# A change to a kernel

A Trainium2 kernel in Tile. Each change is traced through the code before it is run; then its result is given, and at the end why.

## The inputs

From the reference program:

~~~python
D_MODEL = 1024
BATCH = 1
SEQ = 256
DEPTH = 1
N_MEM = 256
D_FF = 2816
NORM_EPS = 1e-6
NEG_INF = -1e30
FORCE_SCORE = 1e4
NSA_HEADS = 8
NSA_GROUPS = 2
NSA_HPG = NSA_HEADS // NSA_GROUPS
NSA_HEAD_DIM = 64
CMP_BLOCK = 32
CMP_STRIDE = 16
CMP_HIDDEN = 256
SEL_BLOCK = 64
SEL_TOPK = 16
WINDOW = 512
WIN_QBLOCK = 128
SEL_QCHUNK = 16
REL_BUCKETS = 32
REL_MAX_DIST = 128
DN_HEADS = 4
DN_HEAD_DIM = 128
DN_CONV = 4
DN_CHUNK = 64
X_HEADS = 4
X_HEAD_DIM = 128
N_BRANCH = 3
NSA_Q = NSA_HEADS * NSA_HEAD_DIM
NSA_KV = NSA_GROUPS * NSA_HEAD_DIM
DN_W = DN_HEADS * DN_HEAD_DIM
X_W = X_HEADS * X_HEAD_DIM
IN_SPLITS = (NSA_Q, 6 * NSA_KV, 3 * NSA_HEADS, 3 * DN_W, DN_HEADS, DN_HEADS, DN_W, X_W)
IN_WIDTH = NSA_Q + 6 * NSA_KV + 3 * NSA_HEADS + 3 * DN_W + 2 * DN_HEADS + DN_W + X_W
DEPTH_2 = 2
D_CONV = D_MODEL // 2
D_POOL = D_MODEL // 2
CONV_K = 31
POOL_WINDOWS = (2, 4, 8, 16)
N_POOL_GROUPS = len(POOL_WINDOWS)
POOL_GROUP = D_POOL // N_POOL_GROUPS
N_BRANCHES = 2
def setup_inputs(seed=0):
    out = dict(first_inputs(seed))
    for name, value in second_inputs(seed + 1).items():
        if name != "x":
            out[name + "_2"] = value
    return out
def setup_inputs(seed=0):
    import zlib
    import numpy as np
    out = dict(_drawn_inputs(seed))
    spreads = {}
    factors = {'ffn1_pre_norm': 2.872,
     'ffn1_post_norm': 4.124,
     'cmp_pos_k': 8.0,
     'dn_out_norm': 3.703,
     'mem_norm': 8.0,
     'mix_post_norm': 4.019,
     'ffn2_pre_norm': 4.852,
     'ffn2_post_norm': 6.469,
     'mixer_norm_g_2': 5.493,
     'b_ada_2': 3.068,
     'conv_b_2': 8.0,
     'conv_ln_g_2': 8.0,
     'conv_ln_b_2': 8.0,
     'b_conv_out_2': 8.0,
     'pool_scale_2': 3.626,
     'ffn_norm_g_2': 3.329,
     'b_router_group_2': 8.0,
     'b_router_expert_2': 8.0}
    for name, (base, spread) in spreads.items():
        noise = np.random.default_rng([zlib.crc32(name.encode()), seed]).standard_normal(out[name].shape)
        drawn = base * np.exp(spread * noise) if base else spread * noise
        out[name] = jnp.asarray(drawn.astype(out[name].dtype))
    for name, factor in factors.items():
        out[name] = (out[name] * factor).astype(out[name].dtype)
    return out
~~~

## The kernel

This version passes the check below. Parts that the changes do not touch are left out, as marked.

~~~python
import ml_dtypes
import numpy as np
from collections import deque
from contextlib import ExitStack
import concourse.bass as bass
import concourse.bacc as bacc
import concourse.tile as tile
from concourse import mybir
from concourse.bass_utils import run_bass_kernel_spmd
F32 = mybir.dt.float32
F32R = mybir.dt.float32r
BF16 = mybir.dt.bfloat16
# ... lines 13 to 16 left out
T = 256
KD = 8
# ... lines 19 to 33 left out
class Packer:
    def __init__(self):
        self.parts = []
        self.off = {}
        self.width = 0
    def add(self, name, arr):
        arr = np.asarray(arr)
        arr = arr.reshape(arr.shape[0], -1)
        if arr.shape[0] < 128:
            arr = np.concatenate([arr, np.zeros((128 - arr.shape[0], arr.shape[1]), np.float32)], 0)
        self.off[name] = (self.width, arr.shape[1])
        self.parts.append(arr)
        self.width += arr.shape[1]
    def array(self):
        return np.ascontiguousarray(np.concatenate(self.parts, 1).astype(np.float32, copy=False))
# ... lines 49 to 66 left out
    same = (i[:, None] // 64) == (i[None, :] // 64)
# ... lines 68 to 92 left out
CAP = 32
MR = 7
W_IN_DN = 1304
def pack(inp):
    I = {n: np.asarray(v) for n, v in inp.items()}
    g = {n: Packer() for n in ("base", "mix", "mixt", "mixb", "l2", "l2b")}
    base, mix = g["base"], g["mix"]
# ... lines 100 to 170 left out
    for l in range(2):
# ... lines 172 to 180 left out
        d[f"ada{l}"] = np.ascontiguousarray(wa.reshape(24, 128, 2048))
# ... lines 182 to 195 left out
class Split:
    def __init__(self, body, raw, hw, eng):
        self.b, self.raw, self.hw, self.eng = body, raw, hw, eng
        self.parts = [None, None]
    def __getitem__(self, i):
        if self.parts[i] is None:
            b, hw = self.b, self.hw
            hi = b.wk.tile([128, 1024], F32R, name="hi", tag="hi", bufs=b.nhl)
            lo = b.wk.tile([128, 1024], F32R, name="lo", tag="lo", bufs=b.nhl)
            src = self.raw[:, i * hw:(i + 1) * hw]
            b.nc.scalar.copy(hi[:, 0:hw], src)
# ... lines 207 to 212 stand in the diff
        nc = tc.nc
        self.es = es
        self.cp = es.enter_context(tc.tile_pool(name="const", bufs=1))
        self.ring = es.enter_context(tc.tile_pool(name="ring", bufs=ring))
        self.seq = deque([self.ring] * ring)
        self.nhl = hl
        self.loeng = nc.vector
        self.keep = es.enter_context(tc.tile_pool(name="keep", bufs=1))
        self.dram = es.enter_context(tc.tile_pool(name="dram", bufs=1, space=bass.MemoryType.DRAM))
        self.tiles = {}
        self.load_consts("base", self.cp)
    def load_consts(self, grp, pool):
        w = sum(x[1] for x in self.off[grp].values())
        t = pool.tile([128, w], self.a["c_" + grp].dtype, name="c_" + grp, bufs=1)
# ... lines 227 to 233 stand in the diff
        self.nw = nw
    def C(self, name, i=None, n=1):
        t = self.tiles[name]
        return t if i is None else t[:, i:i + n]
    S = C
# ... lines 239 to 241 left out
        t = pool.tile([128, 2048], F32, name="raw", tag="raw")
        self.nc.sync.dma_start(t[:, 0:w], ap)
        return t
    def split(self, raw, w=2048, eng=None):
# ... lines 246 to 250 left out
        hi, lo = w[b // 8]
# ... lines 252 to 259 left out
        hi, lo = w
# ... lines 261 to 265 left out
        nc.tensor.matmul(out, lhsT=xh[:, k, tk], rhs=lo[:, c], start=False, stop=False)
        nc.tensor.matmul(out, lhsT=xl[:, k, tk], rhs=hi[:, c], start=False, stop=stop)
    def psw(self, shape, name="w", dt=F32):
        return self.ps.tile(shape, dt, name=name, tag="w", bufs=self.nw)
    def xsplit(self, src, hi, lo):
# ... lines 271 to 295 stand in the diff
            u = self.t1([128, T], "u")
# ... lines 297 to 309 stand in the diff
        self.tiles["half_" + name] = t
        return "half_" + name
    def accs(self):
        return [self.ps.tile([128, 2, T], F32, name=f"acc{i}", tag=f"acc{i}") for i in range(4)]
    def zeros(self, pool):
        zf = pool.tile([128, 1], F32, name="zf", bufs=1)
        self.nc.vector.memset(zf, 0.0)
        self.zr = pool.tile([128, 1], F32R, name="zr", bufs=1)
        self.nc.vector.tensor_copy(self.zr, zf)
    def zero_banks(self, acc):
# ... lines 320 to 343 stand in the diff
            w = self.wslot(a[name + "_gu"][j])
            g = self.psw([128, 2, T], name="gu")
# ... lines 346 to 358 stand in the diff
                if j % 8 == 7:
                    next(side, None)
            if pend is not None:
                down(*pend)
                pend = None
            if j % 2:
                pend = (j // 2, acts)
# ... lines 366 to 376 stand in the diff
    def mem_norm(self, es):
        nc, a = self.nc, self.a
# ... lines 379 to 385 stand in the diff
            u = self.t1([128, T], "u")
            nc.vector.scalar_tensor_tensor(u, m[:, k, :], self.C("mem_norm", k), r, ALU.mult, ALU.mult)
            self.xsplit(u, mh[:, k, :], ml[:, k, :])
        self.memn = (mh, ml)
    def mem_kv(self):
        nc, a = self.nc, self.a
        self.mK = self.b1.tile([128, 4, T], F32, name="mK")
        self.mV = self.b1.tile([128, 2, 512], F32, name="mV")
        for sl in range(2):
            w = self.wslot(a["memk"][sl])
            for i in range(2):
                ps = self.psw([128, T], name="mk")
                self.dense(w, i * KD, self.memn, ps)
                nc.scalar.copy(self.mK[:, sl * 2 + i, :], ps)
        ws = [self.wslot(a["memv"][sl]) for sl in range(2)]
        ps = [self.psw([128, 512], name="mv") for _ in range(2)]
        for k in range(KD):
            for tt in range(2):
                self.mm3t(ps[tt], ws[k // 4][(k % 4) // 2], (k, k % 2), 512, self.memn, tt, k == 0, k == KD - 1)
        for tt in range(2):
            nc.scalar.copy(self.mV[:, tt, :], ps[tt])
# ... lines 407 to 413 stand in the diff
        return self.wk.tile(shape, dt, name=name, tag="m4", bufs=6)
    def m2(self, shape, name, dt=F32):
        return self.wk.tile(shape, dt, name=name, tag="m2", bufs=4)
    def t4(self, shape, name, dt=F32):
        return self.wk.tile(shape, dt, name=name, tag="t4", bufs=self.n4)
    def t2(self, shape, name, dt=F32):
        return self.wk.tile(shape, dt, name=name, tag="t2", bufs=self.n2)
    def t1(self, shape, name, dt=F32):
        return self.wk.tile(shape, dt, name=name, tag="t1", bufs=self.n1)
# ... lines 423 to 438 stand in the diff
            return wk.tile(shape, F32, name=name, bufs=1)
        ws = [self.split(self.load(a["wtok"][s], 1152), 1152) for s in range(2)]
        V = small([128, 2, 256], "V")
        gab = small([128, 2, 32], "gab")
        ps = [self.psw([128, 288], name="tok") for _ in range(2)]
# ... lines 444 to 446 left out
        for tt in range(2):
            nc.vector.tensor_copy(gab[:, tt, :], ps[tt][:, 256:288])
            nc.scalar.copy(V[:, tt, :], ps[tt][:, 0:256])
        th = small([128, 2, 28], "th")
        nc.scalar.activation(th[:, :, 0:24], gab[:, :, 0:24], AF.Tanh, scale=0.5)
        nc.scalar.activation(th[:, :, 24:28], gab[:, :, 28:32], AF.Tanh, scale=0.5)
        sg = small([128, 2, 28], "sgate")
        nc.vector.tensor_scalar(sg, th, 0.5, 0.5, ALU.mult, ALU.add)
        beta = sg[:, :, 24:28]
        z = small([128, 2, 4], "z")
        nc.vector.tensor_tensor(z, gab[:, :, 24:28], C("dtb").unsqueeze(1).to_broadcast([128, 2, 4]), ALU.add)
# ... lines 458 to 501 left out
        ss = self.pc([8, T], "ss8")
        for h in range(8):
            sq = self.t1([128, T], "sq8")
# ... lines 505 to 507 left out
        nc.scalar.activation(r8, ss, AF.Sqrt, bias=C("eps4")[0:8, :], scale=1.0)
# ... lines 509 to 543 left out
        XT, X, MT = [None] * 2, [None] * 2, [None] * 2
# ... lines 545 to 558 left out
            nc.tensor.matmul(pgb, lhsT=C("ones"), rhs=Ald[tt], start=True, stop=True)
# ... lines 560 to 748 left out
        for c in range(4):
            po = self.pn([128, T], "po")
            for tt in range(2):
                nk = (tt + 1) * 128
                P2 = [self.m2([128, 2, 256], "P2") for _ in range(2 if tt else 1)]
                grp = [(b_, g) for b_ in range(2) for g in range(2)]
# ... lines 755 to 780 left out
                nc.vector.tensor_tensor(sm, sm, sg[:, tt, 8:24].rearrange("p (b a c) -> p b a c", b=2, a=2)[:, :, :, c], ALU.mult)
                for b_, g in grp:
# ... lines 783 to 786 left out
                for kt in range(nkt):
                    pT = self.pn([128, 2, 2, 128], "pT")
                    for b_, g in grp:
                        self.tr(pT[:, b_, g, :], Pg[b_][g][:, kt * 128:kt * 128 + 128])
                    t = self.m2([128, 2, 2, 128], "PT")
                    (nc.scalar.copy if kt else nc.vector.tensor_copy)(t, pT)
# ... lines 793 to 796 left out
                PcT = self.e1([15, 2, 128], "PcT")
                nc.scalar.copy(PcT[0:nb], pcT[0:nb])
# ... lines 799 to 806 left out
            self.xsplit(po, nh[:, c, :], nl[:, c, :])
        if dbg:
            dbg("oN", nh.bitcast(F32))
            dbg("oD", dnh.bitcast(F32))
# ... lines 811 to 817 stand in the diff
                nc.tensor.matmul(pl[:, tt, :], lhsT=qm[:, tt * 128:tt * 128 + 128], rhs=self.mK[:, h, :], start=True, stop=True)
            mx = self.wk.tile([128, 2], F32, name="mmx", tag="mmx", bufs=2)
            sm = self.wk.tile([128, 2], F32, name="msm", tag="msm", bufs=2)
            nc.vector.tensor_reduce(mx, pl, AX.X, ALU.max, negate=True)
            nc.vector.tensor_scalar(mx, mx, DN_SCALE, None, ALU.mult)
            P = self.m2([128, 2, 256], "Pm")
            for tt in range(2):
                nc.scalar.activation(P[:, tt, :], pl[:, tt, :], AF.Exp, bias=mx[:, tt:tt + 1], scale=DN_SCALE, accum_out=sm[:, tt:tt + 1])
# ... lines 826 to 837 left out
            self.xsplit(po, mh[:, h, :], ml[:, h, :])
        if dbg:
            dbg("oM", mh.bitcast(F32))
        z4 = self.t4([128, 4, T], "z4")
        pso = self.pc([4, T], "pso")
        for h in range(4):
            sq = self.t1([128, T], "sqo")
            nc.scalar.activation(sq, oT[:, h, :], AF.Square)
            nc.tensor.matmul(pso, lhsT=C("onecol")[:, 7 - h:11 - h], rhs=sq, start=h == 0, stop=h == 3)
        ro = self.t1([4, T], "ro")
        nc.scalar.activation(ro, pso, AF.Sqrt, bias=C("eps")[0:4, :], scale=1.0 / 128)
# ... lines 849 to 866 left out
        def gates(bi):
            G = [self.wk.tile([128, 4, T], F32, name="G", tag="G", bufs=4) for _ in range(2)]
            for c2 in range(4):
                w = self.wslot(a["wbg"][bi * 4 + c2])
                for i in range(2):
                    ps = self.psw([128, T], name="bg")
                    self.dense(w, i * KD, u, ps)
                    nc.scalar.activation(G[c2 // 2][:, (c2 % 2) * 2 + i, :], ps, AF.Tanh, scale=0.5)
            return G
        def branch(n, G, xs):
            for sl in range(2):
                wb = self.wslot(a["wb_" + n][sl])
                for i in range(4):
                    ps = self.psw([128, T], name="br")
# ... lines 881 to 883 left out
                    yield sl, i, t
        G0 = gates(0)
        G2 = gates(2)
        for _ in branch("nsa", G0, (nh, nl)):
# ... lines 888 to 895 left out
        mgh = [self.t4([128, 4, T], "mgh", F32R) for _ in range(2)]
        mgl = [self.t4([128, 4, T], "mgl", F32R) for _ in range(2)]
        for ci in range(KD):
            h_, l_ = mgh[ci // 4][:, ci % 4, :], mgl[ci // 4][:, ci % 4, :]
# ... lines 900 to 905 stand in the diff
            for i in range(2):
# ... lines 907 to 913 stand in the diff
        nc.scalar.activation(ca, C("c"), AF.Silu)
        mod = self.keep.tile([128, 48], F32, name=f"mod{l}")
        for r in range(3):
            acc = self.wk.tile([128, 2048], F32, name="adaacc", tag="adaacc", bufs=1)
            for k in range(KD):
                w = self.load(a[f"ada{l}"][r * KD + k])
                for h in range(2):
                    c = slice(h * 1024, h * 1024 + 1024)
                    if k == 0:
                        nc.vector.tensor_scalar(acc[:, c], w[:, c], ca[:, k:k + 1], None, ALU.mult)
                    else:
                        nc.vector.scalar_tensor_tensor(acc[:, c], w[:, c], ca[:, k:k + 1], acc[:, c], ALU.mult, ALU.add)
                if k < KD - 1:
                    yield
            ps = self.psw([128, 512], "ada")
            for b in range(4):
                nc.tensor.matmul(ps[b * 32:b * 32 + 32], lhsT=C("ones")[:, 0:32], rhs=acc[:, b * 512:b * 512 + 512], start=True, stop=True)
            row = self.wk.tile([128, 512], F32, name="row", tag="row", bufs=1)
            nc.scalar.copy(row, ps)
            pt = self.psw([128, 4, 128], "adat")
            for j in range(4):
                self.tr(pt[:, j, :], row[:, j * 128:j * 128 + 128])
            nc.vector.tensor_copy(mod[:, r * 16:r * 16 + 16].rearrange("p (b j) -> p j b", j=4), pt[:, :, 0:128:32])
            if r == 2:
                nc.vector.tensor_tensor(mod, mod, C(f"b_ada{l}"), ALU.add)
                A = self.keep.tile([128, 16], F32, name=f"modA{l}")
                nc.vector.scalar_tensor_tensor(A[:, 0:8], mod[:, 8:16], 1.0, C(f"mixer_norm_g{l}"), ALU.add, ALU.mult)
                nc.vector.scalar_tensor_tensor(A[:, 8:16], mod[:, 32:40], 1.0, C(f"ffn_norm_g{l}"), ALU.add, ALU.mult)
                self.tiles[f"mod{l}"], self.tiles[f"modA{l}"] = mod, A
            yield
    def extra_ring(self, es, n, name="ringx"):
        p = es.enter_context(self.tc.tile_pool(name=name, bufs=n, reuse_waits="tile"))
        self.seq.extend([p] * n)
        def drop():
# ... lines 948 to 975 stand in the diff
        slots = {}
        def chunk(ci, name, alloc=self.psw):
            if ci // 2 not in slots:
                slots[ci // 2] = self.split(self.pre.pop(ci // 2, None) or self.load(a[f"pin{l}"][ci // 2]))
# ... lines 980 to 984 left out
        acc = self.early.tile([128, 4, T], F32, name="cacc", tag="cacc", bufs=1)
        b2 = self.t1([128, 4], "b2")
        nc.vector.tensor_scalar(b2, C(f"conv_b{l}"), 2.0, None, ALU.mult)
        mu = self.ps.tile([128, T], F32, name="mu", tag="pl")
        def conv():
            for c in range(4):
                nc.vector.tensor_scalar(acc[:, c, :], vp[:, c, 0:T], C(f"conv_w{l}", c * 31), b2[:, c:c + 1], ALU.mult, ALU.add)
                for i in range(1, 31):
                    nc.vector.scalar_tensor_tensor(acc[:, c, :], vp[:, c, i:i + T], C(f"conv_w{l}", c * 31 + i), acc[:, c, :], ALU.mult, ALU.add)
                    if i % 7 == 0:
                        yield
        cv = conv()
        for c in range(4):
            pg = chunk(2 * c, "cg")
            t = self.t1([128, T], "t")
            nc.scalar.activation(t, pg, AF.Tanh, scale=0.5)
# ... lines 1001 to 1004 left out
        for ci in range(16):
            ps = chunk(12 + ci, "gate", self.x4)
            t = self.early.tile([128, T], F32, name="gt", tag="gt", bufs=16)
            nc.scalar.activation(t, ps, AF.Tanh, scale=0.5)
            gt.append(t)
            next(cv, None)
        for _ in cv:
# ... lines 1012 to 1014 left out
        cl = self.early.tile([128, 4, T], F32R, name="cl", bufs=1)
        def norm():
            for c in range(4):
                nc.tensor.matmul(mu, lhsT=C("ones"), rhs=acc[:, c, :], start=c == 0, stop=c == 3)
# ... lines 1019 to 1025 stand in the diff
            yield
            for c in range(4):
                nc.vector.scalar_tensor_tensor(acc[:, c, :], acc[:, c, :], C(f"conv_ln_g{l}", c), r, ALU.mult, ALU.mult)
                nc.scalar.activation(acc[:, c, :], acc[:, c, :], AF.Silu, bias=C(f"conv_ln_b{l}", c))
                self.xsplit(acc[:, c, :], ch[:, c, :], cl[:, c, :])
                yield
        plh = [self.early.tile([128, T], F32R, name="plh", tag="plh", bufs=4) for _ in range(4)]
        pll = [self.early.tile([128, T], F32R, name="pll", tag="pll", bufs=4) for _ in range(4)]
        ln = norm()
        next(ln)
        for g in (3, 2, 1, 0):
# ... lines 1037 to 1039 left out
            nc.scalar.copy(up[:, 16:], ps)
# ... lines 1041 to 1046 left out
            m = self.t1([128, T], "pm")
            nc.gpsimd.tensor_tensor(m[:, 0:16], s[:, 16:32], C("icount")[:, g * 16:g * 16 + 16], ALU.mult)
            nc.gpsimd.tensor_tensor(m[:, 0:16], m[:, 0:16], up[:, 16:32], ALU.subtract)
            nc.vector.scalar_tensor_tensor(m[:, 16:], s[:, 32:], 1.0 / (2 << g), up[:, 32:], ALU.mult, ALU.subtract)
            self.xsplit(m, plh[g], pll[g])
            next(ln, None)
        for _ in ln:
            pass
        self.router_consts(l)
        mh = self.lay.tile([128, KD, T], F32R, name="mh", tag="uh", bufs=1)
# ... lines 1057 to 1060 left out
        for j, ci in enumerate(order):
# ... lines 1062 to 1076 left out
            nc.vector.scalar_tensor_tensor(ml[:, ci, :], g, 0.5, mh[:, ci, :].bitcast(F32), ALU.mult, ALU.subtract)
        rp = self.ps.tile([128, 2, 36], F32, name="rp", tag="pl")
        self.zero(rp.rearrange("p a b -> p (a b)"))
        xt = [[self.x4([128, 4, 128], "xt") for _ in range(2)] for _ in range(2)]
        s4 = self.lay.tile([128, 2, 3], F32, name="s4")
        def sums(n):
            q, c = {3: (0, slice(0, 512)), 6: (1, slice(0, 384)), 7: (2, slice(384, 512))}[n]
            for tt in range(2):
                j = self.early.tile([128, 4, T], F32, name="sqx", tag="cacc", bufs=1).rearrange("p a b -> p (a b)")[:, c]
                nc.scalar.activation(j, xt[tt][n // 4].rearrange("p a b -> p (a b)")[:, c], AF.Square, accum_out=s4[:, tt, q:q + 1])
            if q == 0:
                self.preload(AF.Sqrt, j)
        def route(n):
# ... lines 1090 to 1095 left out
            if n in (3, 6, 7):
                sums(n)
        for sl in range(4):
            w = self.wslot(a[f"pout{l}"][sl])
            for i in range(2):
                n = sl * 2 + i
                ps = self.psw([128, T], "xo")
                for j, k in enumerate(order):
                    self.mm3(ps, w, i * KD + k, (mh, ml), k, j == 0, j == KD - 1)
                nc.vector.scalar_tensor_tensor(x[:, n, :], ps, C(f"mod{l}", 16 + n), x[:, n, :], ALU.mult, ALU.add)
                if n:
# ... lines 1107 to 1115 stand in the diff
        nc.vector.tensor_tensor(self.wra.rearrange("p (k n) -> p k n", n=36), C(f"wr{l}").rearrange("p (k n) -> p k n", n=36),
                                C(f"modA{l}", 8, 8).unsqueeze(2).to_broadcast([128, KD, 36]), ALU.mult)
        ps = self.psw([128, 36], "crow")
        for k in range(KD):
            nc.tensor.matmul(ps, lhsT=C(f"mod{l}", 24 + k).to_broadcast([128, 128]), rhs=C(f"wr{l}")[:, k * 36:k * 36 + 36],
                             start=k == 0, stop=k == KD - 1)
        self.crow = self.lay.tile([128, 36], F32, name="crow")
        nc.vector.tensor_tensor(self.crow, ps, C(f"br{l}"), ALU.add)
    def router(self, rp, xt, s4, l):
        nc, C = self.nc, self.C
        self.uid = 0
        def sm(shape, name=None, dt=F32):
            self.uid += 1
            return self.lay.tile(shape, dt, name=name or f"r{self.uid}")
        def b(v, n):
            return v.unsqueeze(len(v.shape)).to_broadcast(list(v.shape) + [n])
        r = sm([128, 2])
        nc.vector.tensor_reduce(r, s4, AX.X, ALU.add)
        nc.scalar.activation(r, r, AF.Sqrt, bias=C("eps"), scale=1.0 / 1024)
# ... lines 1135 to 1138 left out
        xn = self.lay.tile([128, 2, 1024], F32, name="xn", tag="uh", bufs=1)
        self.xn = [xn[:, tt, :] for tt in range(2)]
        for q in range(2):
            for tt in range(2):
                c = slice(q * 512, q * 512 + 512)
                nc.scalar.activation(self.xn[tt][:, c], xt[tt][q].rearrange("p a b -> p (a b)"), AF.Copy, scale=r[:, tt:tt + 1])
        gl = lg[:, :, 0:4]
        el = lg[:, :, 4:36].rearrange("p t (g j) -> p t g j", g=4)
        def first(v, m, n):
            sh = list(v.shape)
# ... lines 1149 to 1202 left out
        def rest():
            nc.vector.tensor_reduce(pg, eg, AX.X, ALU.add)
            nc.vector.reciprocal(pg, pg)
            e2, w1, w2 = sm([128, 2, 4]), sm([128, 2, 4]), sm([128, 2, 4])
            nc.vector.tensor_tensor(e2, m2, m1, ALU.subtract)
            nc.scalar.activation(e2, e2, AF.Exp)
            nc.vector.tensor_scalar(w1, e2, 1.0, None, ALU.add)
# ... lines 1210 to 1212 left out
            nc.vector.tensor_tensor(w2, w1, e2, ALU.mult)
# ... lines 1214 to 1218 left out
            pcn = self.psw([128, 32], "cnt")
# ... lines 1220 to 1222 left out
            nc.vector.tensor_reduce(cmx, pcn, AX.X, ALU.max)
            self.cmi = self.lay.tile([128, 1], mybir.dt.int32, name="cmi")
            nc.vector.tensor_copy(self.cmi, cmx)
            self.cov = cov
        self.route_rest = rest
# ... lines 1228 to 1248 stand in the diff
            X = []
            for q in range(4):
                ps = self.psw([128, 2, 256], "ga")
                Xq = wk.tile([128, 2, 256], F32, name="Xe", tag="Xe", bufs=4)
                for i in range(2):
                    n = 2 * q + i
                    d = slice(n * 128, n * 128 + 128)
                    for tt in range(2):
                        nc.tensor.matmul(ps[:, i, :], lhsT=self.xn[tt][:, d], rhs=S[tt], start=tt == 0, stop=tt == 1)
                    A, s = C(f"modA{l}", 8 + n), sh[:, n:n + 1]
                    if i:
                        nc.scalar.activation(Xq[:, i, :], ps[:, i, :], AF.Identity, bias=s, scale=A)
# ... lines 1261 to 1270 stand in the diff
                for e in range(NE):
                    ws[e][hf] = self.load(a[f"egu{l}"][NE * p + e, hf])
            pg_ = self.psw([128, 512], "gu")
            for k in range(KD):
                for e in range(NE):
                    nc.tensor.matmul(pg_[e * CAP:e * CAP + CAP], lhsT=X[k // 2][:, k % 2, c0 + e * CAP:c0 + e * CAP + CAP],
# ... lines 1277 to 1279 left out
            pt = self.psw([128, 256 + NE], "sT")
            for tt in range(2):
                Sf = S[tt].rearrange("p e c -> p (e c)")[:, c0:c0 + 128]
                self.tr(pt[:, tt * 128:tt * 128 + 128], Sf)
            for tt in range(2):
                Sf = S[tt].rearrange("p e c -> p (e c)")[:, c0:c0 + 128]
                nc.tensor.matmul(pt[:, 256:256 + NE], lhsT=Sf, rhs=self.cov[:, tt, NE * p:NE * p + NE], start=tt == 0, stop=tt == 1)
            ST = wk.tile([128, T], F32R, name="ST", tag="ST", bufs=2)
            nc.scalar.copy(ST, pt[:, 0:256])
            cw = wk.tile([128, 1], F32, name="cw", tag="cw", bufs=3)
            for e in range(NE):
                nc.vector.tensor_copy(cw[e * CAP:e * CAP + CAP], pt[e * CAP:e * CAP + CAP, 256 + e:257 + e])
            sg = self.t1([128, T], "sg")
            nc.scalar.activation(sg, pg_[:, 0:256], AF.Silu)
            ac = self.t1([128, T], "ac")
            nc.vector.tensor_tensor(ac, sg, pg_[:, 256:512], ALU.mult)
            return ST, cw, ac
        def dn(p, ST, cw, ac):
            wd = [self.load(a[f"edn{l}"][NE * p + e]) for e in range(NE)]
            pt = self.psw([128, 2, 128], "aT")
            for kk in range(2):
                self.tr(pt[:, kk, :], ac[:, kk * 128:kk * 128 + 128])
# ... lines 1302 to 1304 left out
            for hf in range(2):
# ... lines 1306 to 1313 left out
                nc.vector.scalar_tensor_tensor(yl, ps, cw, yh.bitcast(F32), ALU.mult, ALU.subtract)
                yy.append((yh, yl))
            return ST, yy
        def scat(p, ST, yy):
            for n in range(KD):
                o = acc[n // 2][:, n % 2, :]
# ... lines 1320 to 1325 left out
        for p in range(NP):
# ... lines 1327 to 1329 left out
            if p == 0:
                acc = self.accs()
                for t in acc:
# ... lines 1333 to 1337 left out
        for n in range(KD):
            nc.vector.scalar_tensor_tensor(x[:, n, :], acc[n // 2][:, n % 2, :], C(f"mod{l}", 40 + n), x[:, n, :], ALU.mult, ALU.add)
        seq, m = self.seq, self.mring
        self.seq = deque(q for q in seq if q is not m)
        if nxt is not None:
            nxt()
# ... lines 1344 to 1349 stand in the diff
        with self.tc.If(rv > CAP):
            h = [wk.tile([128, 2, T], F32, name="Xe", tag="Xe", bufs=4) for _ in range(4)]
            for n in range(KD):
                ps = self.psw([128, T], "ovt")
                for tt in range(2):
                    d = slice(n * 128, n * 128 + 128)
                    self.tr(ps[:, tt * 128:tt * 128 + 128], self.xn[tt][:, d])
                nc.vector.tensor_scalar(h[n // 2][:, n % 2, :], ps, C(f"modA{l}", 8 + n), C(f"mod{l}", 24 + n), ALU.mult, ALU.add)
            ov = wk.tile([128, 2, 32], F32, name="ov", bufs=1)
            nc.vector.tensor_scalar(ov, self.pos, CAP + 0.5, None, ALU.is_gt)
            nc.vector.tensor_tensor(ov, ov, self.cov, ALU.mult)
            for e in range(32):
                wg = [self.load(a[f"egu{l}"][e, hf]) for hf in range(2)]
                wd = self.load(a[f"edn{l}"][e])
                pr_ = self.psw([128, T], "ovr")
                for tt in range(2):
                    nc.tensor.matmul(pr_[:, tt * 128:tt * 128 + 128], lhsT=ov[:, tt, e:e + 1].to_broadcast([128, 128]),
                                     rhs=C("ident"), start=True, stop=True)
                ro = self.t1([128, T], "ovrow")
                nc.vector.tensor_copy(ro, pr_)
                at = []
                for j in range(2):
                    pu = self.psw([128, 2, T], "ovu")
# ... lines 1373 to 1376 left out
                    sg = self.t1([128, T], "ovs")
                    nc.scalar.activation(sg, pu[:, 0, :], AF.Silu)
                    nc.vector.tensor_tensor(sg, sg, ro, ALU.mult)
                    ac = wk.tile([128, T], F32, name="ova", tag="ova", bufs=2)
                    nc.vector.tensor_tensor(ac, sg, pu[:, 1, :], ALU.mult)
                    at.append(ac)
                for n in range(KD):
                    py = self.psw([128, T], "ovy")
# ... lines 1385 to 1400 stand in the diff
            self.load_consts("l2b", p)
            self.extra_ring(es, extra)
            self.pre = {}
            def prefetch(l, n):
                for i in range(n):
                    self.pre[i] = self.load(self.a[f"pin{l}"][i])
            for l in ls:
# ... lines 1408 to 1432 stand in the diff
    arrays, aps = {}, {}
    for n, arr in d.items():
        arrays[f"in_{n}_dram"] = arr
        aps[n] = nc.dram_tensor(f"in_{n}_dram", arr.shape, mybir.dt.from_np(arr.dtype), kind="ExternalInput").ap()
    out = nc.dram_tensor("out_0_dram", (128, KD, T), F32, kind="ExternalOutput").ap()
    with tile.TileContext(nc, schedule_with_timeline_sim=True) as tc:
        body(tc, aps, off, out)
# ... lines 1440 to 1442 left out
~~~

## The check

Each version is built for the chip and then run in the instruction-level simulator with its race detector on. The run must end, and the outputs must be finite and agree with the reference within bounds. A version can fail by a data race, a semaphore race, a deadlock, NaN or inf, wrong values, a read of memory that it has not written, or a refusal by the build. The simulator fills memory that was never written with NaN and refuses most reads of bytes that still belong to an earlier tile. Tile gives a tile its slot at its first write; tiles of one tag take their slots in the order in which the code first writes them, while other ready work may be reordered; a deadlock over slots is found when the kernel is built.

## Change 1, to the kernel above

~~~diff
--- before.py
+++ after.py
@@ -207,6 +207,22 @@
             self.eng.tensor_tensor(lo[:, 0:hw], src, hi[:, 0:hw].bitcast(F32), ALU.subtract)
             self.parts[i] = (hi, lo)
         return self.parts[i]
+class Sums:
+    def __init__(self, body, n, name, preload=None):
+        self.b, self.n, self.i, self.name, self.pre = body, n, 0, name, preload
+        self.ss = body.psw([128, T], name=name)
+    def add(self, x):
+        b = self.b
+        sq = b.wk.tile([128, T], F32, name="sq", tag="sq", bufs=2) if b.sqs else b.t1([128, T], "sq")
+        b.nc.scalar.activation(sq, x, AF.Square)
+        b.nc.tensor.matmul(self.ss, lhsT=b.C("ones"), rhs=sq, start=self.i == 0, stop=self.i == self.n - 1)
+        self.i += 1
+        if self.i == self.pre:
+            b.preload(AF.Sqrt, sq)
+    def step(self, k, x):
+        self.add(x)
+        if self.i == self.n:
+            self.r = self.b.rsq(self.ss, 1024, self.name + "r")
 class Body:
     def __init__(self, tc, a, off, es, ring=4, hl=3):
         self.tc, self.nc, self.a, self.off = tc, tc.nc, a, off
@@ -227,7 +243,8 @@
         self.nc.scalar.dma_start(t, self.a["c_" + grp])
         for n, (o, ww) in self.off[grp].items():
             self.tiles[n] = t[:, o:o + ww]
-    def phase(self, name, es, n1=6, nw=4):
+    def phase(self, name, es, n1=6, nw=4, sqs=True):
+        self.sqs = sqs
         self.wk = es.enter_context(self.tc.tile_pool(name=name, bufs=2, reuse_waits="tile"))
         self.ps = es.enter_context(self.tc.tile_pool(name=name + "ps", bufs=1, space=PSUM, reuse_waits="tile"))
         self.n1 = n1
@@ -271,25 +288,20 @@
         nc = self.nc
         nc.scalar.copy(hi, src)
         nc.vector.tensor_tensor(lo, src, hi.bitcast(F32), ALU.subtract)
-    def rsq(self, ss_ps, n, name, eps="eps"):
+    def rsq(self, ss_ps, n, name, eps="eps", pool=None):
         nc = self.nc
         s = self.t1([128, T], name + "s")
-        r = self.wk.tile([128, T], F32, name=name, tag="rr", bufs=1)
+        r = (pool or self.keep).tile([128, T], F32, name=name, tag="rr", bufs=1)
         nc.scalar.activation(s, ss_ps, AF.Sqrt, bias=self.C(eps), scale=1.0 / n)
         nc.vector.reciprocal(r, s)
         return r
     def sumsq(self, chunks, name):
+        st = Sums(self, len(chunks), name)
+        for c in chunks:
+            st.add(c)
+        return st.ss
+    def normed(self, x, gain, r):
         nc = self.nc
-        ss = self.psw([128, T], name=name)
-        n = len(chunks)
-        for k, c in enumerate(chunks):
-            sq = self.t1([128, T], "sq")
-            nc.scalar.activation(sq, c, AF.Square)
-            nc.tensor.matmul(ss, lhsT=self.C("ones"), rhs=sq, start=k == 0, stop=k == n - 1)
-        return ss
-    def normed(self, x, gain, name):
-        nc = self.nc
-        r = self.rsq(self.sumsq([x[:, k, :] for k in range(KD)], name + "ss"), 1024, name + "r")
         uh = self.b1.tile([128, KD, T], F32R, name="uh", tag="uh")
         ul = self.b1.tile([128, KD, T], F32R, name="ul", tag="ul")
         for k in range(KD):
@@ -297,13 +309,26 @@
             nc.vector.scalar_tensor_tensor(u, x[:, k, :], self.S(gain, k), r, ALU.mult, ALU.mult)
             self.xsplit(u, uh[:, k, :], ul[:, k, :])
         return uh, ul
-    def postnorm(self, x, h, gain, name):
+    def scaled(self, gain):
         nc = self.nc
-        r = self.rsq(self.sumsq(h, name + "ss"), 1024, name + "r")
+        uh = self.b1.tile([128, KD, T], F32R, name="uh", tag="uh")
+        ul = self.b1.tile([128, KD, T], F32R, name="ul", tag="ul")
+        def step(k, x):
+            nc.scalar.activation(uh[:, k, :], x, AF.Copy, scale=self.S(gain, k))
+            nc.vector.scalar_tensor_tensor(ul[:, k, :], x, self.S(gain, k), uh[:, k, :].bitcast(F32), ALU.mult, ALU.subtract)
+        return (uh, ul), step
+    def postnorm(self, x, h, ss, gain, name, steps=()):
+        nc = self.nc
+        r = self.rsq(ss, 1024, name + "r")
         for k in range(KD):
             t = self.t1([128, T], "t")
             nc.vector.scalar_tensor_tensor(t, h[k], self.S(gain, k), r, ALU.mult, ALU.mult)
             (nc.vector if k % 3 == 2 else nc.gpsimd).tensor_tensor(x[:, k, :], t, x[:, k, :], ALU.add)
+            for f in steps:
+                f(k, x[:, k, :])
+    def preload(self, func, dep):
+        d = self.wk.tile([128, 1], F32, name="pre", tag="pre", bufs=2)
+        self.nc.scalar.activation(d, dep[:, 0:1], func)
     def half(self, name):
         t = self.keep.tile([128, KD], F32, name="half_" + name)
         self.nc.vector.tensor_scalar(t, self.C(name), 0.5, None, ALU.mult)
@@ -320,24 +345,30 @@
         self.zeros(self.wk)
         for t in acc:
             self.zero(t.rearrange("p a b -> p (a b)"))
-    def ffn(self, x, name, side=None, extra=8):
+    def ffn(self, x, name, u, r, steps, side=None, extra=8):
         with ExitStack() as es:
             self.extra_ring(es, extra)
             self.phase(name, es)
-            self.ffn_body(x, name, side)
-    def ffn_body(self, x, name, side, mid=None):
+            return self.ffn_body(x, name, u, r, steps, side)
+    def ffn_body(self, x, name, u, r, steps, side, mid=None):
         nc, a = self.nc, self.a
-        u = self.normed(x, name + "_pre_norm", name + "p")
         acc = self.accs()
         NH = a[name + "_gu"].shape[0]
         self.zero_banks(acc)
-        def down(jj, acts):
+        gain = self.half(name + "_post_norm")
+        def down(jj, acts, st=None):
             w = self.wslot(a[name + "_dn"][jj])
             for n in range(KD):
                 for i in range(2):
                     j = 2 * jj + i
                     out = acc[n // 2][:, n % 2, :]
                     self.mm3(out, w, i * KD + n, acts[i], 0, False, j == NH - 1 and n % 2 == 1)
+                if st and n % 2 and n > 1:
+                    for i in range(2):
+                        st.add(acc[n // 2 - 1][:, i, :])
+            if st:
+                for i in range(2):
+                    st.add(acc[KD // 2 - 1][:, i, :])
         pend = None
         acts = []
         for j in range(NH):
@@ -346,13 +377,16 @@
             for half in range(2):
                 for k in range(KD):
                     self.mm3(g[:, half, :], w, half * KD + k, u, k, k == 0, k == KD - 1)
+            gr = self.wk.tile([128, 2, T], F32, name="gr", tag="gr", bufs=2)
+            nc.vector.tensor_tensor(gr, g, r.unsqueeze(1).to_broadcast([128, 2, T]), ALU.mult)
             sg = self.t1([128, T], "sg")
-            nc.scalar.activation(sg, g[:, 0, :], AF.Silu)
+            nc.scalar.activation(sg, gr[:, 0, :], AF.Silu)
             ac = self.t1([128, T], "ac")
-            nc.vector.tensor_tensor(ac, sg, g[:, 1, :], ALU.mult)
+            nc.gpsimd.tensor_tensor(ac, sg, gr[:, 1, :], ALU.mult)
             ah = self.wk.tile([128, 1, T], F32R, name="ah", tag="ah", bufs=5)
             al = self.wk.tile([128, 1, T], F32R, name="al", tag="al", bufs=5)
-            self.xsplit(ac, ah[:, 0, :], al[:, 0, :])
+            nc.scalar.copy(ah[:, 0, :], ac)
+            nc.gpsimd.tensor_tensor(al[:, 0, :], ac, ah[:, 0, :].bitcast(F32), ALU.subtract)
             acts.append((ah, al))
             if side is not None:
                 next(side, None)
@@ -366,11 +400,12 @@
                 acts = []
             if j == 3 and mid:
                 mid()
-        down(*pend)
         for _ in side or ():
             pass
+        st = Sums(self, KD, name + "qss", preload=2)
+        down(*pend, st)
         h = [acc[n // 2][:, n % 2, :] for n in range(KD)]
-        self.postnorm(x, h, self.half(name + "_post_norm"), name + "q")
+        self.postnorm(x, h, st.ss, gain, name + "q", steps())
     def dense(self, w, b0, x, out, kn=KD):
         for k in range(kn):
             self.mm3(out, w, b0 + k, x, k, k == 0, k == kn - 1)
@@ -379,7 +414,7 @@
         p = es.enter_context(self.tc.tile_pool(name="memx", bufs=1, reuse_waits="tile"))
         m = p.tile([128, KD, T], F32, name="memx")
         nc.scalar.dma_start(m, a["memT"])
-        r = self.rsq(self.sumsq([m[:, k, :] for k in range(KD)], "mss"), 1024, "mr")
+        r = self.rsq(self.sumsq([m[:, k, :] for k in range(KD)], "mss"), 1024, "mr", pool=p)
         mh = p.tile([128, KD, T], F32R, name="mh")
         ml = p.tile([128, KD, T], F32R, name="ml")
         for k in range(KD):
@@ -407,7 +442,7 @@
     def pc(self, shape, name, dt=F32):
         return self.ps.tile(shape, dt, name=name, tag="c", bufs=3)
     def e1(self, shape, name, dt=F32):
-        return self.wk.tile(shape, dt, name=name, tag="e1", bufs=3)
+        return self.wk.tile(shape, dt, name=name, tag="e1", bufs=2)
     def pn(self, shape, name, dt=F32):
         return self.ps.tile(shape, dt, name=name, tag="n", bufs=2)
     def m4(self, shape, name, dt=F32):
@@ -423,16 +458,16 @@
     def tr(self, out, in_, ident=None):
         n = in_.shape[0]
         self.nc.tensor.transpose(out, in_, self.C("ident")[0:n, 0:n])
-    def mixer(self, x, dbg=None):
+    def mixer(self, x, r, steps, dbg=None):
         with ExitStack() as es:
             self.phase("mixer", es, nw=3)
             self.load_consts("mix", self.wk)
             self.load_consts("mixb", self.wk)
             self.n4, self.n2, self.n1 = 8, 7, 3
-            self.mixer_body(x, dbg)
-    def mixer_body(self, x, dbg):
+            self.mixer_body(x, r, steps, dbg)
+    def mixer_body(self, x, r, steps, dbg):
         nc, a, C = self.nc, self.a, self.C
-        u = self.normed(x, "mix_pre_norm", "mp")
+        u = self.normed(x, "mix_pre_norm", r)
         uh, ul = u
         wk = self.wk
         def small(shape, name):
@@ -811,7 +846,7 @@
         mh, ml = self.m4([128, 4, T], "mh", F32R), self.m4([128, 4, T], "ml", F32R)
         for h in range(4):
             ps = wchunk(22 + h, "mq")
-            qm = self.wk.tile([128, T], F32, name="qm", tag="qm", bufs=3)
+            qm = self.wk.tile([128, T], F32, name="qm", tag="qm", bufs=2)
             nc.scalar.copy(qm, ps)
             pl = self.pn([128, 2, 256], "plm")
             for tt in range(2):
@@ -900,6 +935,7 @@
             nc.scalar.mul(h_, mg[ci], 0.5)
             nc.vector.scalar_tensor_tensor(l_, mg[ci], 0.5, h_.bitcast(F32), ALU.mult, ALU.subtract)
         hs = []
+        st = Sums(self, KD, "mqss", preload=2)
         for sl in range(4):
             w = self.wslot(a["wout"][sl])
             ps = (self.pc if sl < 2 else self.pn)([128, 2, T], "ho")
@@ -907,7 +943,11 @@
                 for k in range(KD):
                     self.mm3(ps[:, i, :], w, i * KD + k, (mgh[k // 4], mgl[k // 4]), k % 4, k == 0, k == KD - 1)
                 hs.append(ps[:, i, :])
-        self.postnorm(x, hs, "mix_post_norm", "mq")
+                if len(hs) > 2:
+                    st.add(hs[len(hs) - 3])
+        st.add(hs[-2])
+        st.add(hs[-1])
+        self.postnorm(x, hs, st.ss, "mix_post_norm", "mq", steps())
     def ada(self, l):
         nc, a, C = self.nc, self.a, self.C
         ca = self.keep.tile([128, KD], F32, name=f"ca{l}")
@@ -948,28 +988,23 @@
             self.seq = deque(q for q in self.seq if q is not p)
         es.callback(drop)
         return p
-    def modnorm(self, x, l, which):
-        nc, C = self.nc, self.C
-        r = self.rsq(self.sumsq([x[:, k, :] for k in range(KD)], "nss"), 1024, "nr")
-        sh = C(f"mod{l}")[:, which * 24:which * 24 + 8]
-        for k in range(KD):
-            u = self.t1([128, T], "u")
-            nc.vector.scalar_tensor_tensor(u, x[:, k, :], C(f"modA{l}", which * 8 + k), r, ALU.mult, ALU.mult)
-            yield k, u, sh[:, k:k + 1]
-    def mixer2(self, x, l, dbg=None):
+    def mixer2(self, x, l, r, dbg=None):
         with ExitStack() as es:
             self.early = es.enter_context(self.tc.tile_pool(name=f"l{l}early", bufs=2, reuse_waits="tile"))
-            self.phase(f"l{l}mix", es, n1=6, nw=3)
+            self.phase(f"l{l}mix", es, n1=4, nw=3)
             self.loeng = self.nc.gpsimd
-            self.mixer2_body(x, l, dbg)
+            self.mixer2_body(x, l, r, dbg)
             self.loeng = self.nc.vector
     def x4(self, shape, name):
         return self.ps.tile(shape, F32, name=name, tag="x4", bufs=4)
-    def mixer2_body(self, x, l, dbg):
+    def mixer2_body(self, x, l, r, dbg):
         nc, a, C, wk = self.nc, self.a, self.C, self.wk
         uh = self.lay.tile([128, KD, T], F32R, name="uh", tag="uh", bufs=1)
         ul = wk.tile([128, KD, T], F32R, name="ul", tag="ul", bufs=1)
-        for k, z, sh in self.modnorm(x, l, 0):
+        for k in range(KD):
+            z = self.t1([128, T], "u")
+            nc.vector.scalar_tensor_tensor(z, x[:, k, :], C(f"modA{l}", k), r, ALU.mult, ALU.mult)
+            sh = C(f"mod{l}", k)
             nc.scalar.activation(uh[:, k, :], z, AF.Identity, bias=sh)
             nc.vector.scalar_tensor_tensor(ul[:, k, :], z, sh, uh[:, k, :].bitcast(F32), ALU.add, ALU.subtract)
         u = (uh, ul)
@@ -1019,7 +1054,7 @@
             ss = self.psw([128, T], "vss")
             for c in range(4):
                 nc.vector.scalar_tensor_tensor(acc[:, c, :], mu, -1.0 / 512, acc[:, c, :], ALU.mult, ALU.add)
-                sq = self.t1([128, T], "sq")
+                sq = wk.tile([128, T], F32, name="sq", tag="sq", bufs=2)
                 nc.scalar.activation(sq, acc[:, c, :], AF.Square)
                 nc.tensor.matmul(ss, lhsT=C("ones"), rhs=sq, start=c == 0, stop=c == 3)
             r = self.rsq(ss, 512, "lr", "eps4")
@@ -1107,9 +1142,6 @@
                     route(n - 1)
         route(KD - 1)
         self.router(rp, xt, s4, l)
-    def preload(self, func, dep):
-        d = self.wk.tile([128, 1], F32, name="pre", tag="pre", bufs=2)
-        self.nc.scalar.activation(d, dep[:, 0:1], func)
     def router_consts(self, l):
         nc, C = self.nc, self.C
         self.wra = self.lay.tile([128, KD * 36], F32, name="wra")
@@ -1228,21 +1260,21 @@
     def zero(self, ap):
         self.nc.tensor.matmul(ap, lhsT=self.zr.to_broadcast([128, 128]), rhs=self.zr.to_broadcast([128, ap.shape[1]]), start=True, stop=False)
     def onehots(self, b):
-        S = [self.lay.tile([128, 8, CAP], F32, name="S", tag="S", bufs=4) for _ in range(2)]
+        S = [self.lay.tile([128, 8, CAP], F32, name="S", tag="S", bufs=3) for _ in range(2)]
         for tt in range(2):
             self.nc.vector.tensor_tensor(S[tt], self.pos[:, tt, 8 * b:8 * b + 8].unsqueeze(2).to_broadcast([128, 8, CAP]),
                                          self.C("iota1").unsqueeze(1).to_broadcast([128, 8, CAP]), ALU.is_equal)
         return S
-    def moe(self, x, l, nxt=None):
+    def moe(self, x, l, nxt, st):
         with ExitStack() as es:
             self.mring = self.extra_ring(es, MR, "ringm")
-            self.phase(f"l{l}moe", es, n1=3)
-            self.moe_body(x, l, nxt)
-    def moe_body(self, x, l, nxt):
+            self.phase(f"l{l}moe", es, n1=3, sqs=False)
+            return self.moe_body(x, l, nxt, st)
+    def moe_body(self, x, l, nxt, st):
         nc, a, C, wk = self.nc, self.a, self.C, self.wk
         pos = self.pos
         sh = C(f"mod{l}")[:, 24:32]
-        st = {}
+        grp = {}
         NE = 128 // CAP
         def gather(b):
             S = self.onehots(b) if b else self.S0
@@ -1261,10 +1293,10 @@
                     else:
                         nc.vector.tensor_scalar(Xq[:, i, :], ps[:, i, :], A, s, ALU.mult, ALU.add)
                 X.append(Xq)
-            st[b] = (S, X)
+            grp[b] = (S, X)
         def up(p):
             b = p // 2
-            S, X = st[b]
+            S, X = grp[b]
             c0 = (p % 2) * 128
             ws = [[None, None] for _ in range(NE)]
             for hf in range(2):
@@ -1344,6 +1376,12 @@
         rest, self.seq = self.seq, deque([m] * MR)
         self.overflow(x, l)
         self.seq = rest
+        st = self.sums("lss")
+        for k in range(KD):
+            st.step(k, x[:, k, :])
+        return st.r
+    def sums(self, name):
+        return Sums(self, KD, name)
     def overflow(self, x, l):
         nc, a, C, wk = self.nc, self.a, self.C, self.wk
         rv = nc.values_load(self.cmi[0:1, 0:1], min_val=0, max_val=512)
@@ -1385,16 +1423,15 @@
                     for j in range(2):
                         nc.tensor.matmul(py, lhsT=wd[:, j * 1024 + n * 128:j * 1024 + n * 128 + 128], rhs=at[j], start=j == 0, stop=j == 1)
                     nc.vector.scalar_tensor_tensor(x[:, n, :], py, C(f"mod{l}", 40 + n), x[:, n, :], ALU.mult, ALU.add)
-    def final(self, x, out):
+    def final(self, x, r, out):
         nc, C = self.nc, self.C
         with ExitStack() as es:
             self.phase("final", es)
-            r = self.rsq(self.sumsq([x[:, k, :] for k in range(KD)], "fss"), 1024, "fr")
-            o = self.wk.tile([128, KD, T], F32, name="fo", bufs=1)
             for k in range(KD):
-                nc.vector.scalar_tensor_tensor(o[:, k, :], x[:, k, :], C("final", k), r, ALU.mult, ALU.mult)
-            nc.sync.dma_start(out, o)
-    def layers(self, x, ls=(0, 1), extra=8):
+                o = self.t1([128, T], "fo")
+                nc.vector.scalar_tensor_tensor(o, x[:, k, :], C("final", k), r, ALU.mult, ALU.mult)
+                nc.sync.dma_start(out[:, k, :], o)
+    def layers(self, x, r, ls=(0, 1), extra=8):
         with ExitStack() as es:
             p = es.enter_context(self.tc.tile_pool(name="l2c", bufs=1, reuse_waits="tile"))
             self.load_consts("l2", p)
@@ -1408,25 +1445,38 @@
                 with ExitStack() as e2:
                     self.lay = e2.enter_context(self.tc.tile_pool(name=f"lay{l}", bufs=1, reuse_waits="tile"))
                     self.zeros(self.lay)
-                    self.mixer2(x, l)
-                    self.moe(x, l, (lambda: prefetch(l + 1, 6)) if l + 1 in ls else None)
+                    self.mixer2(x, l, r)
+                    r = self.moe(x, l, (lambda: prefetch(l + 1, 6)) if l + 1 in ls else None, None)
+            return r
 def body(tc, a, off, out):
     nc = tc.nc
     with ExitStack() as es:
         B = Body(tc, a, off, es)
         x = B.keep.tile([128, KD, T], F32, name="x")
-        nc.scalar.dma_start(x, a["xT"])
+        for k in range(0, KD, 2):
+            nc.scalar.dma_start(x[:, k:k + 2, :], a["xT"][:, k:k + 2, :])
+        def to_ffn(name):
+            B.u, f = B.scaled(name + "_pre_norm")
+            B.st = B.sums(name + "p")
+            return f, B.st.step
+        def to_next():
+            B.st = B.sums("nss")
+            return (B.st.step,)
         with ExitStack() as e1:
             B.b1 = e1.enter_context(tc.tile_pool(name="b1", bufs=1))
             with ExitStack() as e2:
                 B.extra_ring(e2, 6)
                 B.phase("ffn1", e2)
-                B.ffn_body(x, "ffn1", B.ada(0), lambda: B.mem_norm(e2))
+                steps = to_ffn("ffn1")
+                for k in range(KD):
+                    for f in steps:
+                        f(k, x[:, k, :])
+                B.ffn_body(x, "ffn1", B.u, B.st.r, to_next, B.ada(0), lambda: B.mem_norm(e2))
                 B.mem_kv()
-            B.mixer(x)
-            B.ffn(x, "ffn2", B.ada(1))
-        B.layers(x)
-        B.final(x, out)
+            B.mixer(x, B.st.r, lambda: to_ffn("ffn2"))
+            B.ffn(x, "ffn2", B.u, B.st.r, to_next, B.ada(1))
+        r = B.layers(x, B.st.r)
+        B.final(x, r, out)
 def kernel(**inputs):
     d, off = pack(inputs)
     nc = bacc.Bacc("TRN2", target_bir_lowering=False, num_devices=1)
~~~

### Trace

1. Hunks in order.
   - `Sums`: a PSUM tile of tag `w`, squares in tag `sq` (2 slots) or `t1`, optional `preload`, and `step`, which ends in `rsq`.
   - `phase`: flag `sqs`.
   - `rsq`: result moves from `wk` to `keep`, tag `rr`, one slot, or to a given pool.
   - `sumsq`, `normed`, `scaled`, `postnorm`: the sum is passed in and per-chunk `steps` run.
   - `ffn_body`: unnormalised `u`, `gr` scaled by `r` (tag `gr`, 2 slots), GpSimd product and low part, sums inside the last `down`.
   - `mem_norm`: `pool=p`. `e1` 3 to 2, `qm` 3 to 2.
   - Mixer: sums among the `wout` chunks.
   - `mixer2`: `n1` 6 to 4, `modnorm` inlined, own `sq`.
   - `moe`: `S` 4 to 3, `st` becomes `grp`, trailing sums. `final` stores per chunk. `body` chains `r`, and x is loaded in four parts.

2. Does the single `rr` slot in `keep` deadlock? Order of writers: ffn1p, then qr, nss, mqr, ffn2p, qr, nss, lr, lss, and so on. The ffn1 `r` is read by every `gr` multiply, j = 0..21. Inside that span `mem_norm` computes another `r` at j == 3. In `keep` that would need the held slot, but `pool=p` puts it in the memory pool. The next `keep` writer is `postnorm`'s `rsq`, written after j = 21.

3. Inside `postnorm`, `f(k, x[:, k, :])` at k = 7 calls `rsq` again and needs the slot of the `r` being used. The eighth read, `scalar_tensor_tensor(t, h[k], ..., r, ...)`, stands before that call in the same trip, so all eight readers precede the new reciprocal. The release depends only on earlier instructions.

4. In `mixer2_body`, `r` is the parameter and `norm` assigns `r`. `norm` is a nested generator, so its `r` is local there. The parameter is read for k = 0..7 before anything else, and `lr` is written afterwards. The lr readers are in `norm`, exhausted by `for _ in ln` before the MoE. The lss writer comes later still.

5. Do the values survive phase ends? `B.st.ss` lies in a phase's PSUM pool, but `step` computes `r` at i == 8, before that pool closes, into `keep`. `B.u` lies in `b1`, which encloses ffn1, mixer and ffn2. `B.ffn(x, "ffn2", B.u, B.st.r, ...)` evaluates its arguments after the mixer returns, so it sees the objects that `to_ffn("ffn2")` made. `layers` receives the nss result of ffn2, and `final` the lss result.

6. `scaled` allocates `uh`/`ul` again in `b1`, one slot each. In the mixer the earlier `u` is last read by the gate matmuls printed well before `postnorm`; the new first write follows the first x update. Readers precede the new writer.

7. Counts of the last `down` (NH = 2816/128 = 22, so `pend` holds jj = 10 with j = 20, 21). Adds at n = 3 read `acc[0]`, at n = 5 `acc[1]`, at n = 7 `acc[2]`, and after the loop `acc[3]`: 8 adds, start at the first and stop at the eighth. Is `acc[0]` complete at n = 3? Its last matmul is n = 1, j = 21, where `stop` is true. ScalarE reads bank 0 while TensorE is issued for another bank, and a same-bank pair across engines gets a dependency. The Trainium skill's PSUM page makes concurrent access to different banks clean.

8. Mixer adds: `len(hs)` 3..8 give indices 0..5, then `hs[-2]` and `hs[-1]` give 6 and 7: eight. At length 3 the bank of `hs[0]` holds both finished halves, while the current matmuls go to the next `ho` tile.

9. PSUM space. In ffn1: four accumulator banks plus `w` with 4. `qss` takes one `w`, and nss another after it; `gu` and ada tiles are transient, and the side generator is drained before `Sums` is built. In the mixer: w 3, c 3, n 2, so 8 banks. `ho` takes two of c and two of n; `mqss` and `ffn2p` take two of w. In the MoE, lss takes one w after the other users.

10. Values in the FFN. The matmul is linear, so (x·gain)W·r per token equals the normalised form. `r` is [128, T], tokens along the free axis, broadcast over the two halves, matching `g`. `gr` reads one PSUM input (`g`) and one SBUF input (`r`), legal by the one-PSUM-input rule on the PSUM page. GpSimd then reads `sg`, `gr`, `ac`, `ah`, all in SBUF; moving the product off PSUM is needed because GpSimd has no PSUM access. An fp32r low part written by GpSimd matches `Split` with `loeng = nc.gpsimd`.

11. `scaled`: `AF.Copy` with a [128,1] scale, then x·gain − hi. hi plus lo reproduces x·gain. The same Copy-with-pointer-scale form stands in `router`. The gain of ffn2 must be resident during the mixer; it was already looked up after the mixer's own pools closed, so its tile outlives them.

12. `S` with 3 slots: S0 takes two, block 1's first tile the third, and its second needs S0's first back. That is last read in `up(1)`. The order of `gather(1)` is in left-out lines. `Xe` has 4 slots, and one block takes all four, read by the same `up` calls, so block 1's gather already needs the `pg_` matmuls of `up(1)` finished. The third slot closes no cycle on the printed lines.

13. `n1=4` in mixer2: `b2` holds one `t1` slot through the convolution, leaving three for `u`, `t` and the like, which are short-lived in the printed lines. The pooling lines that make `s` and `up` are left out. `e1` users other than `PcT` are left out too. `qm` is read within one head, so two slots serve.

14. Space. ffn1 in KiB: ring 80, hi/lo 24, t1 6, ah/al 10, adaacc and row 10, sq 2, gr 4, memory pool 25, b1 24, x 8, rr 1: 194 plus constants and small tiles, against about 208. The constants cannot be summed. In the mixer `rr` moves from `wk` to `keep` at no net change; `sq` adds 2 and `e1`/`qm` give about 2 back; `pre` is small. In the MoE the `keep` kilobyte is offset by the dropped `S`.

15. `moe_body`: the old dictionary's write in `gather` and its read in `up` are renamed, and the later `st` is assigned before its use. With `sqs=False` squares use `t1`, three slots, each freed by its matmul. x after the `If` is read as an ordinary dependency.

16. `final`: each `fo` slot is held until its store completes, with six slots for eight chunks. Split x loads cover k = 0, 2, 4, 6, all eight chunks.

17. No fault follows from the printed lines. The riskiest new access is the one-slot `rr` held through ffn1; it is closed by `pool=p` in `mem_norm`. The remaining doubt lies in the reduced `t1`, `e1` and `S` counts, whose users are partly unseen; a deadlock or space refusal there would come first. The forecast is a pass.

Verdict before the run: it passes the check (chance of passing: 82 in 100).

### Result

The version passed the check.

## Why change 1 passed

A near version deadlocked:

~~~text
DeadlockException: Deadlock detected!
Tile mr_531 (needed by I-533, InstReciprocal from kernel.py::296) is waiting for a slot of tag 'rr' of pool 'keep' (bufs=1); all of that tag's slots are held by ffn1pr_129.
Tile gr_831 (needed by I-832, InstTensorTensor from kernel.py::381) is waiting for a slot of tag 'gr' (without tag= or offset=, a tile's tag is its name) of pool 'ffn1' (bufs=2); all of that tag's slots are held by gr_627, gr_758.
Tile hi_1076 (needed by I-1078, InstTensorCopy from kernel.py::206) is waiting for a slot of tag 'hi' (without tag= or offset=, a tile's tag is its name) of pool 'ffn1' (bufs=3); all of that tag's slots are held by hi_1069, hi_847, hi_854.
[cut]
~~~

From that version to this one:

~~~diff
--- before.py
+++ after.py
@@ -289,8 +289,8 @@
         nc.scalar.copy(hi, src)
         nc.vector.tensor_tensor(lo, src, hi.bitcast(F32), ALU.subtract)
-    def rsq(self, ss_ps, n, name, eps="eps"):
+    def rsq(self, ss_ps, n, name, eps="eps", pool=None):
         nc = self.nc
         s = self.t1([128, T], name + "s")
-        r = self.keep.tile([128, T], F32, name=name, tag="rr", bufs=1)
+        r = (pool or self.keep).tile([128, T], F32, name=name, tag="rr", bufs=1)
         nc.scalar.activation(s, ss_ps, AF.Sqrt, bias=self.C(eps), scale=1.0 / n)
         nc.vector.reciprocal(r, s)
@@ -415,5 +415,5 @@
         m = p.tile([128, KD, T], F32, name="memx")
         nc.scalar.dma_start(m, a["memT"])
-        r = self.rsq(self.sumsq([m[:, k, :] for k in range(KD)], "mss"), 1024, "mr")
+        r = self.rsq(self.sumsq([m[:, k, :] for k in range(KD)], "mss"), 1024, "mr", pool=p)
         mh = p.tile([128, KD, T], F32R, name="mh")
         ml = p.tile([128, KD, T], F32R, name="ml")
~~~

The place most likely to break is the one-slot tag `rr`, which this change moves from `wk` to `keep`. Before the change, ffn1's `r` was fully read inside `normed`, ahead of the j loop. Now `r` is read by `nc.vector.tensor_tensor(gr, g, r.unsqueeze(1)...)` for j = 0 to 21, while `if j == 3 and mid:` calls `mem_norm`, which computes another `r` in the middle of that span.

In the passing version `pool=p` puts that second result in `memx`, so it never asks for the `keep` slot. The next writer of `rr` in `keep` is `postnorm`'s `rsq`, after the loop.

The near version lacks only that argument. Its message names the pair: `mr_531`, needed by I-533 `InstReciprocal`, waits for a slot of tag `rr` of pool `keep`, held by `ffn1pr_129`. The slot is released only after the multiplies of j = 4 to 21, written later. `gr_831` waits for the slots of `gr_627` and `gr_758`, and `hi_1076` waits too. The rest is cut, so the path by which these waits close the cycle is only likely.

The deciding rule: a tile waits while all its tag's slots are held, as the message shows, and the build deadlocks when the reads that would free a slot cannot run before the waiting write. The code supplies the long life of `r`. The build found this, so the near version gave no program; a chip run of the passing version is not run.

The trace in hindsight. The forecast was right. Step 2 decided it: it asked whether the `rr` slot held through j = 0..21 meets the `mem_norm` call at j == 3, and closed that with `pool=p`, the very argument the near version lacks. Step 13 has one false phrase, "holds one `t1` slot through the convolution": `b2` is last read by tap 0 of c = 3, with 30 taps still to come. Step 6 rests partly on left-out lines, since only `gates(0)` and `gates(2)` are printed; steps 12 and 13 say themselves that they do. Step 1 groups four functions too loosely: only `postnorm` is given the sum and runs `steps`, while `sumsq` still builds its sum, `normed` is given `r`, and `scaled` returns a step. The pass settles, for build and simulator, the doubts over the `t1`, `e1` and `S` counts and over the space whose constants step 14 could not sum.

To carry over. When a one-slot result is kept for readers spread over a long loop, look for every call inside that loop that allocates the same tag in the same pool, and name the line that sends it elsewhere.
